# A change to a kernel

A Trainium2 kernel in Tile. Each change is traced through the code before it is run; then its result is given, and at the end why.

## The inputs

From the reference program:

~~~python
D_MODEL = 1024
BATCH = 1
SEQ = 2048
DEPTH = 1
MIX_WIDTH = D_MODEL
SB_WIDTH = D_MODEL // 2
SB_HEADS = 8
SB_HEAD_DIM = SB_WIDTH // SB_HEADS
POOL_WIDTH = MIX_WIDTH - SB_WIDTH
POOL_WINDOWS = (2, 4, 8, 16)
POOL_GROUPS = len(POOL_WINDOWS)
POOL_GROUP_DIM = POOL_WIDTH // POOL_GROUPS
IN_WIDTH = 3 * SB_WIDTH + POOL_WIDTH
D_FF = -(-8 * D_MODEL // (3 * 256)) * 256
Q_BLOCK = 128
N_MOD = 6
EPS = 1e-6
kernel_name = "hybrid_stickbreak_pool_block"
_drawn_inputs = setup_inputs
def setup_inputs(seed: int = 0) -> dict:
    key = jax.random.key(seed)
    ks = jax.random.split(key, 16)
    f32 = jnp.float32
    def nrm(k, shape, fan_in):
        return jax.random.normal(k, shape, f32) * fan_in ** -0.5
    def gain(k):
        return 1.0 + 0.05 * jax.random.normal(k, (DEPTH, D_MODEL), f32)
    return {
        "x": jax.random.normal(ks[0], (BATCH, SEQ, D_MODEL), f32),
        "c": jax.random.normal(ks[1], (BATCH, D_MODEL), f32),
        "w_cond": nrm(ks[2], (DEPTH, D_MODEL, N_MOD * D_MODEL), D_MODEL),
        "b_cond": 0.01 * jax.random.normal(ks[3], (DEPTH, N_MOD * D_MODEL), f32),
        "g_mix_pre": gain(ks[4]),
        "g_mix_post": gain(ks[5]),
        "w_in": nrm(ks[6], (DEPTH, D_MODEL, IN_WIDTH), D_MODEL),
        "w_pool": nrm(ks[7], (DEPTH, POOL_GROUPS, POOL_GROUP_DIM, POOL_GROUP_DIM), POOL_GROUP_DIM),
        "pool_scale": 1.0 + 0.1 * jax.random.normal(ks[8], (DEPTH, POOL_WIDTH), f32),
        "w_out": nrm(ks[9], (DEPTH, MIX_WIDTH, D_MODEL), MIX_WIDTH),
        "g_ffn_pre": gain(ks[10]),
        "g_ffn_post": gain(ks[11]),
        "w_gate": nrm(ks[12], (DEPTH, D_MODEL, D_FF), D_MODEL),
        "w_up": nrm(ks[13], (DEPTH, D_MODEL, D_FF), D_MODEL),
        "w_down": nrm(ks[14], (DEPTH, D_FF, D_MODEL), D_FF),
    }
def setup_inputs(seed=0):
    import zlib
    import numpy as np
    out = dict(_drawn_inputs(seed))
    spreads = {}
    factors = {'b_cond': 3.724}
    for name, (base, spread) in spreads.items():
        noise = np.random.default_rng([zlib.crc32(name.encode()), seed]).standard_normal(out[name].shape)
        drawn = base * np.exp(spread * noise) if base else spread * noise
        out[name] = __import__('jax').numpy.asarray(drawn.astype(out[name].dtype))
    for name, factor in factors.items():
        out[name] = (out[name] * factor).astype(out[name].dtype)
    return out
~~~

## The kernel

This version passes the check below. Parts that the changes do not touch are left out, as marked.

~~~python
import itertools
from contextlib import ExitStack
import concourse.bass as bass
import concourse.tile as tile
from concourse import mybir
from concourse.masks import make_identity
from concourse._compat import with_exitstack
F32 = mybir.dt.float32
F32R = mybir.dt.float32r
AF = mybir.ActivationFunctionType
ALU = mybir.AluOpType
ET = mybir.EngineType
PSUM = bass.MemoryType.PSUM
DRAM = bass.MemoryType.DRAM
P = 128
S = 2048
D = 1024
KC = D // P
HK = KC // 2
# ... lines 20 to 23 left out
DFF = 2816
NF = DFF // P
TB = 512
NTB = S // TB
NT = S // P
# ... lines 29 to 35 left out
RB = PAIRS - 1
# ... lines 37 to 39 left out
def block_kernel(ctx, tc, x, c, w_cond, b_cond, g_mix_pre, g_mix_post, w_in, w_pool,
# ... lines 41 to 43 left out
    of = out[0]
    w_cond, w_in, w_out = w_cond[0], w_in[0], w_out[0]
    w_gate, w_up, w_down = w_gate[0], w_up[0], w_down[0]
    w_pool = w_pool[0]
    def raw(ap):
        return ap.bitcast(F32)
    def split(hi, lo, src, low=nc.vector):
        nc.scalar.copy(hi, src)
        low.tensor_tensor(lo, src, raw(hi), ALU.subtract)
    def rows(w):
        return w.rearrange("(kc p) n -> p kc n", p=P)
    def mm3(ps, terms, first=True, last=True):
        n = len(terms)
        for i, ((lh, ll), (rh, rl)) in enumerate(terms):
            nc.tensor.matmul(ps, lh, rh, start=first and i == 0, stop=False)
            nc.tensor.matmul(ps, lh, rl, start=False, stop=False)
            nc.tensor.matmul(ps, ll, rh, start=False, stop=last and i == n - 1)
    def open_pool(stack, name, bufs=1, side=None):
        kw = {"side": side} if side else {}
        return stack.enter_context(tc.tile_pool(name=name, bufs=bufs, reuse_waits="tile", **kw))
    dram = ctx.enter_context(tc.tile_pool(name="dram", bufs=1, space=DRAM))
    const = ctx.enter_context(tc.tile_pool(name="const", bufs=1))
    def dt(name, shape):
        return dram.tile(shape, F32, tag=name, name=name)
    qd = [[dt(f"qd{i}_{tb}", [2, P, TB]) for tb in range(NTB)] for i in range(4)]
    kd = [[dt(f"kd{i}_{tb}", [2, P, TB]) for tb in range(NTB)] for i in range(4)]
    vd = [dt(f"vd{i}", [TB, HEADS, P]) for i in range(NTB)]
    mtd = [dt(f"mtd{i}", [KC, P, TB]) for i in range(NTB)]
    mld = [dt(f"mld{i}", [HK, P, TB]) for i in range(NTB)]
    x1d = [dt(f"x1d{i}", [P, D]) for i in range(NT)]
# ... lines 74 to 80 stand in the diff
    gfd = dt("gfd", [P, D])
    ident = const.tile([P, P], F32, tag="ident", name="ident")
    make_identity(nc, ident)
    mhalf = const.tile([P, 1], F32, tag="mhalf", name="mhalf")
    nc.vector.memset(mhalf, -0.5)
    sumsq = const.tile([P, 2 * KC], F32, tag="sumsq", name="sumsq")
    mods = {n: const.tile([P, KC], F32, tag=n, name=n) for n in ("af", "bf")}
    mods["bm"], mods["am"] = sumsq[:, 0:KC], sumsq[:, KC:]
    def lay_out(pool, tags, pad):
        for tag, bufs, words in tags:
# ... lines 91 to 97 stand in the diff
        v = pool.tile([P, 1], F32, tag="rs_v", bufs=2, name=f"{name}_v")
        nc.vector.tensor_scalar(v, ss, 1.0 / D, EPS, ALU.mult, ALU.add)
        r = pool.tile([P, 1], F32, tag="rs_r", bufs=4, name=f"{name}_r")
        nc.gpsimd.tensor_tensor(r, v, mhalf, ALU.pow)
        return r
    def modulated_t(pool, new_ps, xs, a, b, name):
        for half in range(2):
            pt = new_ps(f"{name}_pt{half}")
# ... lines 106 to 112 stand in the diff
                    nc.scalar.activation(h32[:, j, :], pt[:, j * P:(j + 1) * P], AF.Identity,
                                         bias=b[:, kc:kc + 1], scale=a[:, kc:kc + 1])
                else:
                    nc.vector.tensor_scalar(h32[:, j, :], pt[:, j * P:(j + 1) * P],
                                            a[:, kc:kc + 1], b[:, kc:kc + 1], ALU.mult, ALU.add)
            yield slice(4 * half, 4 * half + 4), h32
    ph1 = ExitStack()
    order = ExitStack()
    order.enter_context(tc.manual_schedule(engines={ET.PE, ET.Activation, ET.DVE, ET.Pool}))
    psp = ctx.enter_context(tc.tile_pool(name="ps1", bufs=2, space=PSUM, reuse_waits="tile"))
    c1 = open_pool(ph1, "c1")
# ... lines 124 to 131 left out
    def bank_cycle(*tags):
        tags = itertools.cycle(tags)
        return lambda name: psum(next(tags), 1, name)
# ... lines 135 to 174 left out
        ps = t_ps(f"cp{part}")
# ... lines 176 to 182 left out
        hi, lo = (tokp.tile([P, D], F32R, tag=tag, name=f"gs{part}{tag}") for tag in ("xt", "xs"))
# ... lines 184 to 186 left out
        for _ in range(5):
            yield
        for half in range(2):
# ... lines 190 to 225 left out
        for _ in range(1 if part in (2, 5) else 6):
            yield
        if part in (2, 5):
# ... lines 229 to 235 left out
        for part in (2, 3, 4, 5):
# ... lines 237 to 243 left out
        for _ in end:
            yield
    def normed_rows(tb, j, xs=None):
# ... lines 247 to 250 left out
            xs = tokp.tile([P, D], F32, tag="xs", name=f"xs{tb}_{j}")
# ... lines 252 to 264 left out
    def tokens(tb, k, cols=slice(0, TB)):
# ... lines 266 to 271 left out
        ht[tb] = (pool.tile([P, KC, TB], F32R, tag="hi", name=f"hth{tb}"),
                  pool.tile([P, KC, TB], F32R, tag="lo", name=f"htl{tb}"))
    def put_tokens(tb, j, xs):
        hi, lo = ht[tb]
        cols = slice(j * P, (j + 1) * P)
        for kcs, h32 in modulated_t(tokp, t_ps, xs, mods["am"], mods["bm"], f"x{tb}_{j}"):
# ... lines 278 to 289 left out
        xs = normed_rows(tb, 0)
# ... lines 291 to 296 left out
        pool, tag, bufs = (tokp, "e", 2) if tb < 2 else (wst, "e", 1)
        both = pool.tile([P, 2, TB], F32R, tag=tag, bufs=bufs, name=f"{name}_{tb}")
# ... lines 299 to 312 left out
        def take():
            if m is None:
                nc.scalar.copy(u[:, 16:], ps)
            else:
                nc.scalar.mul(u[:, 16:], ps, 1.0 / win)
                nc.scalar.copy(m, ps)
            if tb == 2:
                nc.scalar.mul(u[:, 0:16], halo[g], 1.0 / win)
            else:
                nc.gpsimd.tensor_copy(u[:, 0:16], halo[g])
            nc.gpsimd.tensor_copy(halo[g], u[:, TB:TB + 16])
        yield take
        prev, step, ahead, n = u, 1, 1, 0
# ... lines 326 to 365 left out
    def chunk_load(chunk, th, pair=None, w32=None):
        kind, m = chunk
        nm = f"w{kind}{m}_{th}"
        if w32 is None:
            w32 = wst.tile([P, KC, P], F32, tag="w32", name=f"{nm}_32")
# ... lines 371 to 374 left out
        return [wsp.tile([P, KC, P], F32R, tag=f"w{n}", name=f"{nm}_{n}") for n in "hl"]
# ... lines 376 to 378 left out
    def chunk_lo(c, part, eng=nc.gpsimd):
        ks = slice(2 * part, 2 * part + 2)
        eng.tensor_tensor(c[2][:, ks, :], c[0][:, ks, :], raw(c[1][:, ks, :]), ALU.subtract)
    def chunk_split(c, part, eng=nc.gpsimd):
# ... lines 383 to 385 left out
        loaded = dict(enumerate(loaded))
        todo = {}
# ... lines 388 to 392 left out
        for at in sorted(at for at in todo if at < 0):
# ... lines 394 to 420 left out
        kind, m = chunk
# ... lines 422 to 450 left out
        done = [0] * len(sides)
        for n, _ in enumerate(main):
# ... lines 453 to 456 left out
        for ops, _, _ in sides:
# ... lines 458 to 461 left out
    early = [hb.tile([P, 4, D], F32, tag=tag, name=f"early_{tag}") for tag in ("hi", "lo")]
# ... lines 463 to 465 left out
    turned = hc.tile([P, KC, TB], F32, tag="hi", name="turned")
    wcs = hc.tile([P, 4, 2, TB], F32, tag="lo", name="wcs")
    loaded = []
# ... lines 469 to 472 left out
    halves = [slice(half * TB, (half + 1) * TB) for half in range(2)]
# ... lines 474 to 478 left out
    ready = [row_load(0, j) for j in range(4)]
# ... lines 480 to 499 left out
        for half in range(2):
# ... lines 501 to 509 left out
    def columns(ps, src, first=0, by=None, start=None):
        by = ones[0:src.shape[0], 0:1] if by is None else by
# ... lines 512 to 516 left out
        both, rest = (t.rearrange("p (m k) -> p m k", m=2)[:, :, ks] for t in (sumsq, colv[:, 0:2 * KC]))
# ... lines 518 to 522 left out
    def modulate(tb, kc, src, lows=()):
        hi, lo = tokens(tb, kc)
        a, b = mods["am"][:, kc:kc + 1], mods["bm"][:, kc:kc + 1]
        h32 = tokp.tile([P, TB], F32, tag="h32", bufs=4, name=f"h{tb}_{kc}")
        nc.scalar.activation(hi, src, AF.Identity, bias=b, scale=a)
# ... lines 528 to 531 left out
        for low in lows:
# ... lines 533 to 549 left out
        ps = first_ps[n, tb]
        for some in parts:
# ... lines 552 to 569 left out
    loaded.append(chunk_load(chunks[2], 0, [tokp.tile([P, KC, P], F32R, tag="xs", name=f"third{n}") for n in "hl"], new_acc(1).rearrange("p (k n) -> p k n", k=KC)))
    late_pieces = [piece_load(1, kc) for kc in range(KC)]
    ht[1] = [hb.tile([P, 2, HK, TB], F32R, tag="hi", name="ht1a")]
# ... lines 573 to 578 left out
    for part in range(2):
# ... lines 580 to 607 left out
        for some in blocks:
# ... lines 609 to 623 left out
    ps1 = psum("w0", 1, "am_columns1")
# ... lines 625 to 630 left out
    columns(ps1, acc, start=False)
# ... lines 632 to 640 left out
    loaded.append(chunk_load(chunks[3], 0, [tokp.tile([P, KC, P], F32R, tag="xt", name=f"fourth{n}") for n in "hl"]))
    loaded.append(chunk_load(chunks[4], 0, ()))
    load_ahead()
    ht[1].append(hc.tile([P, 2, HK, TB], F32R, tag="lo", name="ht1b"))
# ... lines 645 to 662 left out
    spare = hc.tile([P, 4, D], F32, tag="hi", name="spare")
    bias_load(2)
    rest = rest_of_cond()
# ... lines 666 to 681 left out
        for _ in rest:
# ... lines 683 to 705 left out
            wp.append([pool.tile([P, P], F32R, tag=f"wp{n}{g}", bufs=1, name=f"wp{n}{g}") for n in "hl"])
# ... lines 707 to 713 left out
        w32 = hc.tile([P, KC, TB], F32, tag="hi", name="wo32")
        parts = hc.tile([P, 2, 4, TB], F32R, tag="lo", name="wo_parts")
        jobs = [(k, half) for k in (4, 5, 6, 7, 0, 1, 2, 3) for half in range(2)]
        def load(i):
            k, half = jobs[i]
            nc.sync.dma_start(w32[:, i % KC], w_out[k * P:(k + 1) * P, half * TB:(half + 1) * TB])
# ... lines 720 to 725 left out
        for _ in range(6):
# ... lines 727 to 747 left out
        for part in range(4):
# ... lines 749 to 824 left out
        wh = att.tile([P, TB], F32R, tag="wth", bufs=4, name=f"wth{nm}")
        wl = att.tile([P, TB], F32R, tag="wtl", bufs=4, name=f"wtl{nm}")
# ... lines 827 to 831 left out
        first = sc == tb and b == 0
# ... lines 833 to 870 left out
    for _ in range(START // 2):
        next(fill)
    taken = START // 2
    begin = psum("z2", 1, "begin")
    nc.vector.memset(begin, 0.0)
    nc.vector.tensor_copy(begin[:, TB - P:], ident)
    z_ps, t_ps, av_ps, mm_only = bank_cycle(*('z0', 'z1')), bank_cycle(*('w0', 'w1', 'a1')), bank_cycle(*('a0',)), bank_cycle(*('mm',))
    steps = [(u, i) for u in units for i in range(4)]
    def wo_load():
        nonlocal wo_next
# ... lines 881 to 889 stand in the diff
            m32, parts = wst.tile([P, KC, P], F32, tag="w32", name=f"m32_{T}"), (slice(0, KC),)
        else:
            if not m32s:
                m32s.append(op0.tile([P, KC, P], F32, tag="w32", name="m32"))
            m32, parts = m32s[0], (slice(0, HK), slice(HK, KC))
        if T in SEQUENCE[:2]:
            if not l32s:
                both = wst.tile([P, 2, TB], F32R, tag="e", bufs=1, name="l32s")
                l32s.extend(raw(both[:, n]).rearrange("p (k t) -> p k t", k=HK) for n in range(2))
            l32 = l32s.pop(0)
# ... lines 900 to 909 left out
        mh = wsp.tile([P, KC, P], F32R, tag="wh", name=f"mh_{T}")
        ml = wsp.tile([P, KC, P], F32R, tag="wl", name=f"ml_{T}")
        for half in range(2):
# ... lines 913 to 915 left out
    def mix_products(T, mh, ml):
        pss = []
        for nh in range(2):
            cs2 = slice(nh * TB, (nh + 1) * TB)
            pss.append(f_ps(f"mix{T}_{nh}"))
            for k in range(KC):
                mm3(pss[nh], [((mh[:, k, :], ml[:, k, :]), (wo[k][0][:, cs2], wo[k][1][:, cs2]))],
                    first=k == 0, last=k == KC - 1)
# ... lines 924 to 936 left out
    waiting = []
    spent = 0.0
    for n in range(len(steps) + OFF):
        late_values = len(waiting) > LAG and waiting[0][0][1] == waiting[0][0][2] and waiting[0][1] == 0
        if len(waiting) > LAG and not late_values:
            values_step(*waiting.pop(0))
# ... lines 943 to 953 left out
        if late_values:
            values_step(*waiting.pop(0))
# ... lines 956 to 962 left out
        for pool, here in ((hb, not wo and taken >= HB_FREE), (ha, len(wo) == 4 and fill is None)):
            if here:
                hi, lo = (pool.tile([P, 4, D], F32R, tag=tag, name=f"wo_{pool.name}{tag}")
# ... lines 966 to 984 left out
    order.close()
    ph1.close()
    ring = open_pool(ctx, "ring", bufs=RB)
    SBT = S // 2
    NTS = SBT // P
    HF = NF // 2
    used = [0]
    def operand(name):
        used[0] += 1
        pool = fx if fx is not None and used[0] % (RB + 1) == 0 else ring
        return [pool.tile([P, TB], F32R, tag=f"w{n}", bufs=1 if pool is fx else RB, name=f"{name}_{n}") for n in "hl"]
# ... lines 996 to 1007 stand in the diff
    gm = op.tile([P, D], F32, tag="gm", bufs=1, name="gm")
    nc.sync.dma_start(gm, gmd)
    def after_mix(T):
        pss = mixed.pop(T)
        if T == SEQUENCE[-1]:
# ... lines 1013 to 1018 left out
        halves = [slice(nh * TB, (nh + 1) * TB) for nh in range(2)]
# ... lines 1020 to 1030 left out
    def ffn_rows(T, xt, x1):
        s2 = op.tile([P, 1], F32, tag="s2", name=f"s2_{T}")
        nc.scalar.activation(xt, x1, AF.Square, accum_out=s2)
        r2 = rstd_of(op, s2, f"fr{T}")
        if T != SEQUENCE[-1]:
            nc.vector.tensor_scalar_mul(xt, x1, r2)
            return xt
        def scale():
            xs = ft("gf", f"x1s{T}", (P, D))
            nc.vector.tensor_scalar_mul(xs[:, 0:TB], x1[:, 0:TB], r2)
            nc.scalar.mul(xs[:, TB:], x1[:, TB:], r2)
            return xs
        return scale
# ... lines 1044 to 1079 stand in the diff
        turn_back = sb == 1 and j == 0
        def load():
            if kind == "g":
                w32 = ring.tile([P, 2, KC, P], F32, tag="w32", bufs=1, name=f"{name}_32")
                w32 = [w32[:, i] for i in range(2)]
            else:
                w32 = [ft(f"w32{i}", f"{name}_32{i}", (P, KC, P)) for i in range(2)]
            for i, f in enumerate((j, j + HF)):
                (nc.scalar if turn_back else nc.sync).dma_start(w32[i], rows(src)[:, :, f * P:(f + 1) * P])
            st["a11"], st["a12"], st["s1"], st["a22"] = quarters(w32)
        def s3():
            st["s3"] = ft("sr", f"{name}_s3")
            nc.gpsimd.tensor_tensor(st["s3"], st["a11"], st["s1"], ALU.subtract)
        def s1():
            nc.gpsimd.tensor_tensor(st["s1"], st["s1"], st["a22"], ALU.add)
        def s2():
            st["s2"] = ft("sr", f"{name}_s2")
            nc.gpsimd.tensor_tensor(st["s2"], st["s1"], st["a11"], ALU.subtract)
        def s4():
# ... lines 1099 to 1141 stand in the diff
            s = ss[i, tb] = ft("s", f"s{sb}_{j}_{i}{tb}")
            nc.vector.tensor_tensor(s, ps, rest, ALU.add)
            nc.scalar.activation(s, s, AF.Silu)
        def keep(n, s):
            nc.sync.dma_start(ga[sb][n][:, j, :], s)
        def take_up(i, tb, ps, rest):
            s = ss[i, tb]
            u = ft("cu", f"cu{sb}_{j}_{i}{tb}")
            nc.vector.tensor_tensor(u, ps, rest, ALU.add)
            nc.gpsimd.tensor_tensor(s, s, u, ALU.mult)
            if (i, tb) != (0, 1):
                keep({(0, 0): "a11", (1, 1): "a22", (1, 0): "a12"}[i, tb], s)
                return
            a11, a12, a22 = ss[0, 0], ss[1, 0], ss[1, 1]
            s3, s2, s4 = (ft("gs", f"g{n}{sb}_{j}") for n in ("s3", "s2", "s4"))
            def sums():
                for n, t, x, y, op in (("s3", s3, a11, s, ALU.subtract), ("s1", s, s, a22, ALU.add),
                                       ("s2", s2, s, a11, ALU.subtract), ("s4", s4, a12, s2, ALU.subtract)):
                    nc.gpsimd.tensor_tensor(t, x, y, op)
                    keep(n, t)
                    yield
            if j == HF - 1:
                slow.append(sums())
                return
# ... lines 1166 to 1177 stand in the diff
            eng.tensor_tensor(t, x, y, op)
            yield n, t
    def down_sums(j):
        st = []
        def load():
            for i, n0 in ((j, 0), (j, TB), (j + HF, 0), (j + HF, TB)):
                st.append(ft("tr", f"wd{i}_{n0}"))
                nc.sync.dma_start(st[-1], w_down[i * P:(i + 1) * P, n0:n0 + TB])
            st.append(combine(nc.gpsimd, *st))
        def one():
            n, t = next(st[4])
            nc.sync.dma_start(td[n][:, j, :], t)
        return [load] + [one] * 4
    def raw_tokens(tags, sb, i):
        r = []
        for n, tag in enumerate(tags):
            t = ft(tag, f"hs{sb}_{i}_{n}", (P, HK, P))
            half, k = n % 2, n // 2 * HK
# ... lines 1196 to 1249 stand in the diff
    def down(sb, dn):
        st = {}
        slots = ["s"] * 4 + ["u2", "u2", "u3", "u3"]
        wd_rows = w_down.rearrange("(i j p) n -> i p j n", p=P, i=2)
        quads = []
        def start():
            st["gf"] = gf = ft("gf", f"gf{sb}", (P, D))
            nc.sync.dma_start(gf, gfd)
            st["ss"] = sumsq.rearrange("p (r h) -> p r h", h=2)
            for n in ("v", "u"):
                st[n] = [ft(slots.pop(0), f"y{sb}_{n}{i}") for i in range(HK)]
        def add_block(ps, i, j, g, w):
            cols = slice(i * P, (i + 1) * P)
            mm3(ps, [((g[0][:, cols], g[1][:, cols]), w)], first=j == 0, last=j == HF - 1)
        def phase(n, a, b, parts, held=0):
            if b[0] == "b":
                src = wd_rows[b[1] == "2"][:, :, (b[2] == "2") * TB:][:, :, 0:TB]
            else:
                src = td[b]
            ph = {}
            QF = 3 if n == "p1" else 4
            def chunk(j):
# ... lines 1272 to 1276 left out
                        t = ring.tile([P, 4, TB], F32, tag="w32", bufs=1, name=f"g{name}")
# ... lines 1278 to 1283 left out
                def load_w():
                    ph["w", j] = t = ft("tr", f"w{name}")
                    nc.sync.dma_start(t, src[:, j, :])
                def split_gw():
                    pairs = []
                    for kind, s in (("g", ph["gq", j // QF][j % QF // 2][:, j % QF % 2, :]), ("w", ph["w", j])):
                        pair = operand(f"{kind}{name}")
                        split(*pair, s)
                        pairs.append(pair)
# ... lines 1293 to 1299 stand in the diff
                if j % QF == 0:
                    s.ahead.append((5, load_g))
                s.ahead.append((5, load_w))
                if j == HF - 1:
                    s.take = [(1 + m + (i if n == "p3" and m < 2 else 2 * i), lambda i=i, f=f: f(i, ph["ps"][i]))
                              for i in range(HK) for m, f in enumerate(parts)]
                return s
            def held_load():
                for kind, rows_of in (("g", ga[sb][a]), ("w", src)):
                    ph[kind] = t = dn().tile([P, held, TB], F32, tag=f"{kind}k", bufs=1, name=f"{kind}k{sb}{n}")
                    nc.sync.dma_start(t, rows_of[:, HF - held:, :])
            def held_chunk(j):
                def split_gw():
                    ph[j] = [[dn().tile([P, TB], F32R, tag=f"{kind}k{l}", bufs=held, name=f"{kind}{sb}{n}_{j}{l}") for l in "hl"]
# ... lines 1314 to 1323 left out
            if held:
                def tail(i):
                    def mm():
                        for j in range(HF - held, HF):
                            add_block(ph["ps"][i], i, j, *ph[j])
                    total, weigh, bank, other = parts
                    if i == HK - 1:
                        after = [(i, total), (i - 1, bank), (i, weigh), (i - 1, other), (i, bank), (i, other)]
                    else:
                        after = [(i - 1, other)] * (i > 0) + [(i, total)] + [(i - 1, bank)] * (i > 0) + [(i, weigh)]
# ... lines 1334 to 1340 left out
        def half_done(t, row, half, junk, eng=nc.gpsimd):
            square(t, row, half, junk)
            eng.tensor_tensor(t, t, st["gf"][:, half * TB:(half + 1) * TB], ALU.mult)
# ... lines 1344 to 1358 left out
        def store(row, half, src, queue):
            T = sb * NTS + row
            queue.dma_start(of[T * P:(T + 1) * P, half * TB:(half + 1) * TB], src)
        def last_finish(row, half, t, src, cut, queue=nc.sync):
# ... lines 1363 to 1369 left out
        def finish(row, c):
            r = st["ss"][:, row, 0:1]
            T = sb * NTS + row
# ... lines 1373 to 1423 left out
        def last_parts(kind, half, row):
# ... lines 1425 to 1431 left out
                nc.vector.tensor_tensor(ps, ps, st["gf"][:, half * TB:(half + 1) * TB], ALU.mult)
            def bank(i, ps):
# ... lines 1434 to 1444 left out
        for n, a, b, parts in (
                ("p1", "a11", "b11", [p1]),
                ("p2", "a12", "b21", [p2, lambda i, ps: first_half_done(i, ps)]),
                ("p6", "s2", "t2", [p6]),
                ("p7", "s3", "t3", [p7]),
                ("p5", "s1", "t1", [p6, p5, p5_done]),
                ("p4", "a22", "t4", p4_parts),
                ("p3", "s4", "b22", p3_parts)):
            r += phase(n, a, b, parts, HELD if sb and n == "p3" else 0)
        r[0].ahead.append((0, start))
# ... lines 1455 to 1481 stand in the diff
            ahead.setdefault(max(n - k, -1), []).append(do)
    split_to = 0
    def split_up_to(n):
        nonlocal split_to
        while split_to < len(steps) and sum(s.pairs for s in steps[n:split_to + 1]) <= PAIRS:
            steps[split_to].split()
            split_to += 1
            if split_to == 4 and n == 0:
                add_last_x(*last_rows)
# ... lines 1491 to 1501 stand in the diff
                last_x.append(m32s[0].rearrange("p k t -> p (k t)"))
                nc.sync.dma_start(last_x[0], xf[T * P:(T + 1) * P, :])
# ... lines 1504 to 1509 stand in the diff
                if tag == "w320":
# ... lines 1511 to 1518 stand in the diff
        if len(late) > 1:
            put_h2(*late.pop(0))
# ... lines 1521 to 1534 stand in the diff
    def next_side():
        nonlocal side
# ... lines 1537 to 1543 stand in the diff
            do()
        s.ps = s.mm()
# ... lines 1546 to 1557 stand in the diff
        for k, do in s.take:
            takes.setdefault(n + k, []).append(do)
    for n in sorted(takes):
        for do in takes[n]:
            do()
    order2.close()
    dnst.close()
_INS = ["x", "c", "w_cond", "b_cond", "g_mix_pre", "g_mix_post", "w_in", "w_pool", "pool_scale",
        "w_out", "g_ffn_pre", "g_ffn_post", "w_gate", "w_up", "w_down"]
# ... lines 1567 to 1582 left out
~~~

## The check

Each version is built for the chip and then run in the instruction-level simulator with its race detector on. The run must end, and the outputs must be finite and agree with the reference within bounds. A version can fail by a data race, a semaphore race, a deadlock, NaN or inf, wrong values, a read of memory that it has not written, or a refusal by the build. The simulator fills memory that was never written with NaN and refuses most reads of bytes that still belong to an earlier tile. Tile gives a tile its slot at its first write; tiles of one tag take their slots in the order in which the code first writes them, while other ready work may be reordered; a deadlock over slots is found when the kernel is built.

## Change 1, to the kernel above

~~~diff
--- before.py
+++ after.py
@@ -74,7 +74,8 @@
     h2d = [dt(f"h2d{i}", [P, KC, P]) for i in range(NT)]
     ga = [{n: dt(f"ga{sb}{n}", [P, NF // 2, TB]) for n in ("a11", "a12", "s1", "s2", "s3", "s4", "a22")} for sb in range(2)]
     f0d = [dt(f"f0d{i}", [P, TB]) for i in range(NT // 2)]
-    lated = {n: [dt(f"late{n}{i}", [P, 4, P]) for i in range(4)] for n in ("t1", "t4")}
+    lated = [dt(f"late{i}", [P, 4, P]) for i in range(4)]
+    pd = [dt(f"pd{sb}", [P, NF // 2, 4, TB]) for sb in range(2)]
     td = {n: dt(f"td{n}", [P, NF // 2, TB]) for n in ("t1", "t2", "t3", "t4")}
     wod = [dt(f"wod{k}", [2, P, D]) for k in range(KC)]
     gmd = dt("gmd", [P, D])
@@ -91,7 +92,7 @@
             pool.tile([P, words], F32, tag=tag, bufs=bufs, name=f"first_{tag}")
         pool.tile([P, pad], F32, tag="pad", bufs=1, name="pad")
     lay_out(const, (), 48)
-    fx = None
+    fx = op = None
     def ft(tag, name, shape=(P, TB)):
         return fx.tile(list(shape), F32, tag=tag, bufs=FT[tag], name=name)
     def rstd_of(pool, ss, name):
@@ -106,7 +107,7 @@
             for j in range(4):
                 kc = 4 * half + j
                 nc.tensor.transpose(pt[:, j * P:(j + 1) * P], xs[:, kc * P:(kc + 1) * P], ident)
-            h32 = ft("tr", f"{name}_h{half}", (P, 4, P)) if pool is fx else pool.tile([P, 4, P], F32, tag="h32", bufs=4, name=f"{name}_h{half}")
+            h32 = ft("tr", f"{name}_h{half}", (P, 4, P)) if pool is fx else pool.tile([P, 4, P], F32, tag="h32", bufs=8 if pool is op else 4, name=f"{name}_h{half}")
             for j in range(4):
                 kc = 4 * half + j
                 if half:
@@ -881,9 +882,13 @@
         for l in range(2):
             nc.sync.dma_start(raw(wo[wo_next][l]), wod[wo_next][l])
         wo_next += 1
-    SEQUENCE = [sb * NT // 2 + half * 4 + i for sb in range(2) for i in range(4) for half in range(2)]
+    SEQUENCE = [0, 1, 8, 9, 2, 10, 3, 11, 4, 12, 5, 13, 6, 14, 7, 15]
     mixed = {}
-    f_ps = bank_cycle("mm", "z0", "z1", "z2", "w0", "w1", "a0", "a1")
+    BANKS = ("mm", "z0", "z1", "z2", "w0", "w1", "a0", "a1")
+    def banks(*order):
+        return bank_cycle(*(BANKS[i] for i in order))
+    f_ps = banks(*range(8))
+    low_ps = None
     def mix_load(T):
         tb, cols = T // 4, slice((T % 4) * P, (T % 4 + 1) * P)
         if T in SEQUENCE[:2]:
@@ -996,12 +1001,54 @@
     def new_ops(pool, sb, names):
         return {n: (pool.tile([P, HK, TB], F32R, tag=f"{n}h", bufs=1, name=f"{n}h{sb}"),
                     pool.tile([P, HK, TB], F32R, tag=f"{n}l", bufs=1, name=f"{n}l{sb}")) for n in names}
-    EARLY = ("b11", "b21", "t2", "t3")
-    LATE = ("t1", "t4", "b22")
-    def put(ops, n, cols, src, low=nc.vector):
-        split(ops[n][0][:, :, cols], ops[n][1][:, :, cols], src, low)
+    MAIN = ("t2", "t3", "t1", "t4", "b22")
+    def split_by_bank(hi, lo, src):
+        if low_ps is None:
+            return split(hi, lo, src)
+        nc.scalar.copy(hi, src)
+        n = 1
+        for d in src.shape[1:]:
+            n *= d
+        both = low_ps("rounded")[:, 0:n]
+        if len(src.shape) == 3:
+            both = both.rearrange("p (a b) -> p a b", a=src.shape[1])
+        nc.scalar.copy(both, raw(hi))
+        nc.vector.tensor_tensor(lo, src, both, ALU.subtract)
+    def put(pair, cols, src, by=split):
+        by(*(t[:, :, cols] for t in pair), src)
+    def inner_tiles(p, pool, *names):
+        r = {}
+        for n in names:
+            if n == "y22":
+                t = pool.tile([P, 2, 2, TB], F32R, tag=n, bufs=1, name=f"{n}{p}")
+                r[n] = (t[:, 0], t[:, 1])
+            else:
+                r[n] = tuple(pool.tile([P, HK, TB], F32R, tag=f"{n}{l}", bufs=1, name=f"{n}{p}{l}") for l in "hl")
+        return r
+    def inner_sums(y, i, low, high, by):
+        cols = slice(i * P, (i + 1) * P)
+        put(y["ya"], cols, low, by)
+        yield
+        put(y["y22"], cols, high[:, 2:4], by)
+        yield
+        (x11, x21), (x12, x22) = ((t[:, 0:2], t[:, 2:4]) for t in (low, high))
+        nc.vector.tensor_tensor(x11, x12, x11, ALU.subtract)
+        nc.gpsimd.tensor_tensor(x12, x22, x12, ALU.subtract)
+        yield
+        nc.gpsimd.tensor_tensor(x22, x22, x11, ALU.subtract)
+        nc.gpsimd.tensor_tensor(x21, x21, x22, ALU.subtract)
+        yield
+        yield
+        put(y["v32"], cols, high, by)
+        yield
+        put(y["v14"], cols, low, by)
+        yield
+    def pair_of(pool, tag, name):
+        return tuple(pool.tile([P, HK, TB], F32R, tag=f"{tag}{l}", bufs=1, name=f"{name}{l}") for l in "hl")
     h2st, b22st = ExitStack(), ExitStack()
-    ops = new_ops(open_pool(h2st, "ops0"), 0, EARLY)
+    ops, ys, opools = {}, {}, {}
+    opools["0"] = open_pool(h2st, "ops0")
+    ys["p1"] = inner_tiles("p1", opools["0"], "ya", "v14", "v32", "y22")
     op2st = ExitStack()
     op = open_pool(op2st, "op2", bufs=2)
     op0 = open_pool(op2st, "op0")
@@ -1044,36 +1091,99 @@
     def add_last_x(xt, x1):
         nc.vector.tensor_tensor(x1, x1, xt, ALU.add)
         nc.sync.dma_start(x1d[SEQUENCE[-1]], x1)
-    held_rows = {}
+    held_rows, waiting_sums = {}, []
     def put_h2(T, xs, pool=None):
-        i, second = T % NTS % HK, T % NTS >= HK
-        cols = slice(i * P, (i + 1) * P)
-        for kcs, h32 in modulated_t(pool or op, f_ps, xs, mods["af"], mods["bf"], f"f{T}"):
+        for ready in waiting_sums:
+            for _ in ready:
+                pass
+        waiting_sums.clear()
+        i = T % NTS
+        for kcs, h32 in modulated_t(pool or op, low_ps or f_ps, xs, mods["af"], mods["bf"], f"f{T}"):
             nc.sync.dma_start(h2d[T][:, kcs, :], h32)
-            if T >= NTS:
-                continue
-            low_k = kcs.start == 0
-            if not second:
-                n = "b11" if low_k else "b21"
-                put(ops, n, cols, h32)
-                held_rows[n] = h32
-            elif low_k:
-                held_rows["b12"] = h32
-            else:
-                t3, t2 = held_rows["b12"], held_rows["b11"]
-                nc.vector.tensor_tensor(t3, h32, t3, ALU.subtract)
-                put(ops, "t3", cols, t3)
-                nc.vector.tensor_tensor(t2, t3, t2, ALU.add)
-                put(ops, "t2", cols, t2)
-                for n, t in (("t1", h32), ("t4", held_rows["b21"])):
-                    nc.gpsimd.tensor_tensor(t, t, t2, ALU.subtract)
-                    nc.sync.dma_start(lated[n][i], t)
+            if i < HK and kcs.start == 0:
+                if T < NTS:
+                    held_rows[i] = h32
+                else:
+                    waiting_sums.append(inner_sums(ys["p1"], i, held_rows[i], h32, split))
     steps = []
     class Step:
         def __init__(self, pairs, split, mm, take=()):
             self.pairs, self.split, self.mm, self.take, self.ahead = pairs, split, mm, list(take), []
     def quarters(w32):
         return [w32[i][:, k:k + HK, :].rearrange("p k n -> p (k n)") for i in (0, 1) for k in (0, HK)]
+    def rows_of(src, k0, f):
+        return rows(src)[:, k0:k0 + HK, f * P:(f + 1) * P]
+    def inner(q, j):
+        p = f"p{q + 1}"
+        name = f"{p}_{j}"
+        st = {}
+        def load():
+            m = HF * q + j
+            if m == 0 or m != 1 and (2 * HF - 1 - m) % 3 == 2:
+                w = ring.tile([P, 2, KC, P], F32, tag="w32", bufs=1, name=f"{name}_32").rearrange("p i k n -> p (i k n)")
+                st["g"], st["u"] = w[:, 0:TB], w[:, TB:2 * TB]
+                if m == 0:
+                    st["s12"], st["s34"] = w[:, 2 * TB:3 * TB], w[:, 3 * TB:]
+            else:
+                w = ft(f"w32{int(m == 1 or (2 * HF - 1 - m) % 3 == 0)}", f"{name}_32", (P, 2, TB))
+                st["g"], st["u"] = w[:, 0], w[:, 1]
+            for n, src in (("g", w_gate), ("u", w_up)):
+                nc.sync.dma_start(st[n].rearrange("p (k n) -> p k n", k=HK), rows_of(src, q * HK, j))
+        half = TB // 2
+        one, two = slice(0, half), slice(half, TB)
+        def sum_tile(n):
+            if n not in st:
+                st[n] = ft("sr", f"{name}_{n}")
+            return st[n]
+        def s12():
+            t, g, u = sum_tile("s12"), st["g"], st["u"]
+            nc.gpsimd.tensor_tensor(t[:, one], u[:, one], u[:, two], ALU.add)
+            nc.gpsimd.tensor_tensor(t[:, two], t[:, one], g[:, one], ALU.subtract)
+        def s34():
+            t, g, u = sum_tile("s34"), st["g"], st["u"]
+            nc.gpsimd.tensor_tensor(t[:, one], g[:, one], u[:, one], ALU.subtract)
+            nc.gpsimd.tensor_tensor(t[:, two], g[:, two], st["s12"][:, two], ALU.subtract)
+        def step(w, part, v, vpart, bank, after, split_first=True):
+            def split_w():
+                if split_first:
+                    pair = operand(f"{name}_{w}")
+                    cols = two if w == "u" else slice(0, TB)
+                    split_by_bank(*(t[:, cols] for t in pair), st[w][:, cols])
+                    st[w + "r"] = [x.rearrange("p (k n) -> p k n", k=HK) for x in pair]
+            def mm():
+                st[bank] = (e_ps if bank in "de" else p_ps)(f"{bank}{name}")
+                (wh, wl), (th, tl) = st[w + "r"], ys[p][v]
+                mm3(st[bank], [((wh[:, 2 * part + k, :], wl[:, 2 * part + k, :]), (th[:, 2 * vpart + k, :], tl[:, 2 * vpart + k, :]))
+                               for k in range(2)])
+            return Step(1, split_w, mm, [(1, do) for do in after])
+        def keep(kind, sb, t):
+            nc.sync.dma_start(pd[sb][:, j, 2 * q + kind, :], t)
+        def done(kind, sb, ps, rest):
+            t = ft("s", f"{name}_c{kind}{sb}")
+            nc.vector.tensor_tensor(t, ps, rest, ALU.add)
+            keep(kind, sb, t)
+        def take_p1():
+            st["p1"] = ft("p1", f"p1{name}")
+            nc.scalar.copy(st["p1"], st["a"])
+        def take_p5():
+            st["u4"] = ft("u4", f"u4{name}")
+            nc.scalar.copy(st["u4"], st["e"])
+        def take_p6():
+            st["u2"] = ft("u2", f"u2{name}")
+            nc.vector.tensor_tensor(st["u2"], st["f"], st["p1"], ALU.add)
+            nc.gpsimd.tensor_tensor(st["u4"], st["u4"], st["u2"], ALU.add)
+        def take_p7():
+            st["u3"] = ft("u3", f"u3{name}")
+            nc.vector.tensor_tensor(st["u3"], st["h"], st["u2"], ALU.add)
+        r = [step("g", 0, "ya", 0, "a", [take_p1]),
+             step("s12", 0, "v14", 0, "e", [take_p5]),
+             step("s12", 1, "v32", 1, "f", [take_p6], False),
+             step("g", 1, "ya", 1, "b", [lambda: done(0, 0, st["b"], st["p1"])], False),
+             step("s34", 0, "v32", 0, "h", [take_p7, lambda: done(1, 1, st["e"], st["u3"])]),
+             step("u", 1, "v14", 1, "i", [lambda: done(1, 0, st["i"], st["u3"])]),
+             step("s34", 1, "y22", 0, "d", [lambda: done(0, 1, st["d"], st["u4"])], False)]
+        r[0].ahead = [(9, load), (5, s12), (4, s34)]
+        return r
     def matrix(kind, src, sb, j, take):
         name = f"{kind}{sb}_{j}"
         st = {}
@@ -1099,43 +1209,57 @@
             st["s4"] = ft("sr", f"{name}_s4")
             nc.gpsimd.tensor_tensor(st["s4"], st["a12"], st["s2"], ALU.subtract)
         def plus(tag, ps, rest):
-            t = ft("tr" if turn_back else tag, f"{tag}{name}")
+            t = ft("tr" if turn_back else "gs" if tag == "u4" and kind == "u" and sb == j == 0 else tag, f"{tag}{name}")
             nc.vector.tensor_tensor(t, ps, rest, ALU.add)
             return t
-        def take_p1(ps):
-            st["p1"] = ft("tr" if turn_back else "cu" if sb == j == 0 and kind == "u" else "p1", f"p1{name}")
-            nc.scalar.copy(st["p1"], ps)
+        def first_two():
+            return (px[sb, j][:, n + int(kind == "u")] for n in (0, 2))
         def take_p6(ps):
-            st["u2"] = plus("u2", ps, st["p1"])
+            st["u2"] = plus("u2", ps, next(first_two()))
         def take_p7(ps):
             st["u3"] = plus("u3", ps, st["u2"])
         def take_p5(ps):
             take(1, 1, ps, st["u3"])
             st["u4"] = plus("u4", ps, st["u2"])
-        def step(w, t, after):
+        def step(w, t, after, late=1):
             def split_w():
                 h, l = operand(f"{name}_{w}")
-                split(h, l, st[w])
+                (split if turn_back else split_by_bank)(h, l, st[w])
                 st[w + "r"] = [x.rearrange("p (k n) -> p k n", k=HK) for x in (h, l)]
             def mm():
-                st["ps"] = ps = f_ps(f"{t}_{name}")
+                st["ps", w] = ps = g_ps(f"{t}_{name}")
                 (wh, wl), (th, tl) = st[w + "r"], ops[t]
                 mm3(ps, [((wh[:, k, :], wl[:, k, :]), (th[:, k, :], tl[:, k, :])) for k in range(HK)])
                 return ps
             s = Step(1, split_w, mm)
-            s.take = [(1, lambda: after(s.ps))]
+            s.take = [(late, lambda: after(st["ps", w]))]
             return s
-        r = [step("a11", "b11", take_p1),
-             step("a12", "b21", lambda ps: take(0, 0, ps, st["p1"])),
-             step("s2", "t2", take_p6),
+        r = [step("s2", "t2", take_p6),
              step("s3", "t3", take_p7),
              step("s1", "t1", take_p5),
-             step("a22", "t4", lambda ps: take(1, 0, ps, st["u3"])),
+             step("a22", "t4", lambda ps: take(1, 0, ps, st["u3"]), 4 if turn_back else 1),
              step("s4", "b22", lambda ps: take(0, 1, ps, st["u4"]))]
-        short = 3 if turn_back and kind == "g" else 5
-        r[0].ahead = [(5 if short == 3 else 8, load), (short, s3), (short, s1),
-                      (short - 1, s2), (-4 if sb == j == 0 else 1, s4)]
+        r[0].take.append((2 if turn_back else 1, lambda: take(0, 0, *first_two())))
+        if turn_back:
+            r.insert(0, r.pop(3))
+            r[0].ahead = [(5, load), (3, s3), (3, s1), (2, s2), (1, s4)] if kind == "g" else [(7, load), (5, s3), (5, s1), (4, s2), (3, s4)]
+        elif sb == j == 0:
+            r[0].ahead = [(12, load), (9, s3), (9, s1), (8, s2), (6, s4)] if kind == "g" else [(9, load), (5, s3), (5, s1), (5, s2), (4, s4)]
+        elif sb == 0 and j == 1 and kind == "g":
+            r[0].ahead = [(7, load), (6, s3), (6, s1), (5, s2), (4, s4)]
+        else:
+            r[0].ahead = [(11, load), (9, s3), (9, s1), (8, s2), (7, s4)]
         return r
+    px = {}
+    def first_products_load(sb, j):
+        if sb:
+            t = opools["1"].tile([P, 4, TB], F32, tag="px", bufs=2, name=f"px1_{j}")
+        elif j == 0:
+            t = opools["0"].tile([P, 4, TB], F32, tag="y22", bufs=1, name="px0_0")
+        else:
+            t = opools["0b"].tile([P, 4, TB], F32, tag=("v32l", "v32h")[j % 2], bufs=1, name=f"px0_{j}")
+        px[sb, j] = t
+        nc.sync.dma_start(t, pd[sb][:, j])
     def gate_up(sb, j):
         ss = {}
         def take_gate(i, tb, ps, rest):
@@ -1166,12 +1290,8 @@
             for _ in sums():
                 pass
         g, u = matrix("g", w_gate, sb, j, take_gate), matrix("u", w_up, sb, j, take_up)
-        r = g[:2] + u[:2] + g[2:4] + u[2:4] + g[4:] + u[4:] if sb == j == 0 else g + u
-        if sb == 0 and j > 0:
-            for i, at in [(j - 1, {HF - 2: 7, HF - 1: 1}.get(j, 10))] + [(j, 9)] * (j == HF - 1):
-                for n, op in zip((8, 5, 4, 2, 0), down_sums(i)):
-                    r[at].ahead.append((n, op))
-        return r
+        g[0].ahead.insert(0, (6, lambda: first_products_load(sb, j)))
+        return g[:3] + u[:3] + g[3:] + u[3:] if sb == j == 0 else g + u
     def combine(eng, b11, b12, b21, b22):
         for n, t, x, y, op in (("t3", b12, b22, b12, ALU.subtract), ("t2", b11, b12, b11, ALU.add),
                                ("t1", b22, b22, b11, ALU.subtract), ("t4", b21, b21, b11, ALU.subtract)):
@@ -1196,54 +1316,76 @@
             nc.sync.dma_start(t, h2d[sb * NTS + half * HK + i][:, k:k + HK, :])
             r.append(t)
         return r
-    def late_operands():
-        slots = ["tr"] * 4 + ["gs"] * 3 + ["u4"] + ["s"] * 4
-        todo = [(n, i) for n in ("b22", "t1", "t4") for i in range(HK)]
-        loaded = []
-        def load():
-            if len(loaded) < len(todo):
-                n, i = todo[len(loaded)]
-                t = ft(slots[len(loaded) % len(slots)], f"{n}{i}_raw", (P, HK, P))
-                nc.sync.dma_start(t, lated[n][i] if n in lated else h2d[HK + i][:, HK:KC, :])
-                loaded.append(t)
-        def puts():
-            def b22(low, *cols):
-                for i in cols:
-                    hi, lo = (t[:, :, i * P:(i + 1) * P] for t in ops["b22"])
-                    if low:
-                        nc.vector.tensor_tensor(lo, loaded[i], raw(hi), ALU.subtract)
-                    else:
-                        nc.scalar.copy(hi, loaded[i])
-            b22(False, *range(HK))
+    def second_operands():
+        def load(i):
+            r = []
+            for T, tag in ((i, "gs"), (NTS + i, "cu")):
+                r.append(ft(tag, f"y{T}_raw", (P, HK, P)))
+                nc.sync.dma_start(r[-1], h2d[T][:, HK:KC, :])
+            return r
+        yield
+        yield
+        yield
+        nxt = load(0)
+        put_h2(*late.pop(0), fx)
+        yield
+        yield
+        yield
+        ys["p2"] = inner_tiles("p2", opools["0r"], "ya")
+        ys["p2"].update(inner_tiles("p2", opools["0b"], "v14", "v32", "y22"))
+        yield
+        for i in range(HK):
+            now, nxt = nxt, load(i + 1) if i + 1 < HK else None
             yield
-            b22(True, 0, 1)
-            yield
-            yield
-            for n in ("t1", "t4"):
-                for m in range(HK):
-                    put(ops, n, slice(m * P, (m + 1) * P), loaded[todo.index((n, m))])
+            for _ in inner_sums(ys["p2"], i, *now, split_by_bank):
                 yield
-                if n == "t1":
-                    b22(True, 2, 3)
+                yield
+    def main_operands():
+        for n, tag in (("t2", "ya"), ("t3", "v14"), ("t1", "v32")):
+            ops[n] = pair_of(opools["0"], tag, n)
+        tags = ["gs"] * 3 + ["gf"]
+        raw = raw_tokens(tags, 0, 0)
+        yield
+        yield
+        yield
+        for i in range(HK):
+            cols = slice(i * P, (i + 1) * P)
+            for n, t in combine(nc.gpsimd, *raw):
+                yield
+                if n == "t4":
+                    nc.sync.dma_start(lated[i], t)
+                else:
+                    put(ops[n], cols, t, split_by_bank)
+                yield
+            if i + 1 < HK:
+                raw = raw_tokens(tags, 0, i + 1)
+                for _ in range(3):
                     yield
-            yield
-            put_h2(*late.pop(0), fx)
-            yield
-        for _ in slots:
-            load()
-        return puts
+    def rest_operands():
+        ops["b22"] = pair_of(opools["0r"], "ya", "b22")
+        ops["t4"] = pair_of(opools["0b"], "v14", "t4")
+        loaded = {}
+        for n, tags in (("b22", ("gs", "gs", "gs", "gf")), ("t4", ["tr"] * 4)):
+            for i, tag in enumerate(tags):
+                t = loaded[n, i] = ft(tag, f"{n}{i}_raw", (P, HK, P))
+                nc.sync.dma_start(t, lated[i] if n == "t4" else h2d[HK + i][:, HK:KC, :])
+        yield
+        yield
+        for n in ("b22", "t4"):
+            for i in range(HK):
+                put(ops[n], slice(i * P, (i + 1) * P), loaded[n, i])
+                if i % 2:
+                    yield
     def token_operands():
         raw = raw_tokens(["sr"] * 4, 1, 0)
         yield
         for i in range(HK):
             cols = slice(i * P, (i + 1) * P)
-            b11, b12, b21, b22 = raw
-            for n, t in (("b11", b11), ("b21", b21), ("b22", b22)):
-                put(ops, n, cols, t)
-                yield
+            put(ops["b22"], cols, raw[3])
+            yield
             for n, t in combine(nc.gpsimd, *raw):
                 yield
-                put(ops, n, cols, t)
+                put(ops[n], cols, t)
             if i + 1 < HK:
                 raw = raw_tokens(["sr"] * 4, 1, i + 1)
                 yield
@@ -1293,7 +1435,7 @@
                     ph[j] = pairs
                 def mm():
                     if j == 0:
-                        ph["ps"] = [f_ps(f"dn{sb}{n}_{i}") for i in range(HK)]
+                        ph["ps"] = [d_ps[sb](f"dn{sb}{n}_{i}") for i in range(HK)]
                     for i in range(HK):
                         add_block(ph["ps"][i], i, j, *ph[j])
                 s = Step(2, split_gw, mm)
@@ -1455,27 +1597,48 @@
         return r
     dnst = ExitStack()
     pools = {}
+    p_ps, e_ps = banks(2, 3, 0, 1), banks(4, 5)
+    g_ps = banks(4, 2, 3, 0, 1, 5)
+    d_ps = banks(6, 7, 3, 0, 1, 5, 4, 2), banks(4, 2, 1, 5, 6, 7, 3, 0)
     def halves():
         def switch():
             nonlocal ops, h2st
             h2st.close()
             b22st.close()
             h2st = ExitStack()
-            ops = new_ops(open_pool(h2st, "ops1"), 1, EARLY + LATE)
+            opools["1"] = open_pool(h2st, "ops1")
+            ops = new_ops(opools["1"], 1, MAIN)
         def last():
             h2st.close()
             pools[1] = open_pool(dnst, "dn1")
-        r = []
+        def back(first):
+            nonlocal g_ps, low_ps
+            g_ps, low_ps = (banks(1, 5, 4, 2, 6), None) if first else (banks(7, 3, 0, 1, 5, 6), banks(4, 2))
+        r, at, left = [], {}, []
+        for q in range(2):
+            at[second_operands if q == 0 else main_operands] = len(r)
+            for j in range(HF):
+                s = inner(q, j)
+                r += s[:1] + left + s[1:6]
+                left = s[6:]
+        at[rest_operands] = len(r) - 2
+        for i in range(HF):
+            for n, op in zip((0, 4, 6, 8, 10), down_sums(i)):
+                r[16 + 12 * i + n].ahead.append((0, op))
         for sb in range(2):
             for j in range(HF):
-                r += gate_up(sb, j)
+                s = gate_up(sb, j)
+                if sb and j < 2:
+                    s[0].ahead.append((0 if j == 0 else 5, lambda j=j: back(j == 0)))
+                r += s[:1] + left + s[1:]
+                left = []
             d = down(sb, lambda sb=sb: pools[sb])
             d[0].ahead.insert(0, (0, last if sb else switch))
             if sb == 0:
-                ops1_at = len(r) + 1
+                at[token_operands] = len(r) + 1
             r += d
-        return r, ops1_at
-    steps, ops1_at = halves()
+        return r, {n: f for f, n in at.items()}, at[rest_operands] + 14
+    steps, sides, DENSE = halves()
     ahead = {}
     for n, s in enumerate(steps):
         for k, do in s.ahead:
@@ -1491,11 +1654,11 @@
     late, last_x = [], []
     def produce(T):
         nonlocal fx, split_to
+        if T == SEQUENCE[-2]:
+            ahead[-1].pop(0)()
         if T == SEQUENCE[-1]:
-            ahead[-1].pop(0)()
-            while split_to < 2:
-                steps[split_to].split()
-                split_to += 1
+            steps[0].split()
+            split_to = 1
         if T not in mixed:
             parts = mix_split(*mix_add(*mix_load(T)))
             if T == SEQUENCE[-1]:
@@ -1504,6 +1667,8 @@
             for _ in mix_products(*parts):
                 pass
         if T == SEQUENCE[-1]:
+            for _ in range(2):
+                ahead[-1].pop(0)()
             hts.close()
             fx = open_pool(ctx, "fx", side="right")
             for tag, bufs in FT.items():
@@ -1511,8 +1676,8 @@
                     for l in "hl":
                         fx.tile([P, TB], F32R, tag=f"w{l}", bufs=1, name=f"first_w{l}")
                 fx.tile([P, D if tag in ("gf", "w320", "w321") else TB], F32, tag=tag, bufs=bufs, name=f"first_{tag}")
-            ahead[-1].pop(3)()
-            ops.update(new_ops(open_pool(b22st, "opsr", side="right"), 0, LATE[2:]))
+            ahead[-1].pop(0)()
+            opools["0r"] = open_pool(b22st, "opsr", side="right")
     for n, T in enumerate(SEQUENCE[:-1]):
         late.append((T, ffn_rows(T, *after_mix(T))))
         produce(SEQUENCE[n + 1])
@@ -1521,14 +1686,14 @@
     order2 = ExitStack()
     order2.enter_context(tc.manual_schedule(engines={ET.PE, ET.Activation, ET.DVE, ET.Pool}))
     last_rows, last_scale = after_mix(SEQUENCE[-1]), []
+    low_ps = banks(6, 7)
     def end_of_rows(n):
         if n == 0:
             put_h2(*late.pop(0))
-        if n == 1:
+        if n == 2:
             late.append((SEQUENCE[-1], last_scale[0]()))
             op2st.close()
-            ops.update(new_ops(open_pool(h2st, "ops0b"), 0, LATE[:2]))
-    sides = {0: late_operands(), ops1_at: token_operands}
+            opools["0b"] = open_pool(h2st, "ops0b")
     takes, side, slow = {}, None, []
     for do in ahead.pop(-1):
         do()
@@ -1537,7 +1702,7 @@
         if slow:
             if next(slow[0], 0) == 0:
                 slow.pop()
-        elif side is not None and (n < HF or n % 2) and next(side, 0) == 0:
+        elif side is not None and (n < DENSE or n % 2) and next(side, 0) == 0:
             side = None
     for n, s in enumerate(steps):
         for do in ahead.get(n, []):
@@ -1546,12 +1711,11 @@
         end_of_rows(n)
         split_up_to(n)
         if n in sides:
+            for _ in side or ():
+                pass
             side = sides[n]()
         if n == 0:
-            next(side)
             last_scale.append(ffn_rows(SEQUENCE[-1], *last_rows))
-        if n == 2:
-            next_side()
         for do in takes.pop(n, []):
             do()
         next_side()
~~~

### Trace

1. Hunks in order.
- DRAM: `lated` becomes four tiles; `pd[sb]` is added.
- `op = None` is set early, and the `h32` tag of `op` goes to 8 buffers.
- `SEQUENCE` is reordered; `banks`, `low_ps`, `split_by_bank`, `inner_tiles` and `inner_sums` are new.
- Pool "ops0" holds `ya`, `v14`, `v32`, `y22`.
- `put_h2` queues inner sums.
- `inner` adds 7 steps for each of 22 (q, j). `matrix` drops two products and reads `px` instead.
- Side generators `second_operands`, `main_operands` and `rest_operands` are new, and `token_operands` is shortened.
- Bank cycles `p_ps`, `e_ps`, `g_ps`, `d_ps`, `back`, the `ahead[-1]` pops and the opening of "ops0b" change.

2. Algebra of `inner`. Take A = [g1 g2; u1 u2], with B columns being the two token blocks. `s12` gives S1 = u1+u2 and S2 = S1-g1. `s34` gives S3 = g1-u1 and S4 = g2-S2. `inner_sums` leaves x11 = T1, x12 = T3, x22 = T2 and x21 = B21-T2 = -T4. `v32` is (T3, T2) and `v14` is (T1, -T4).
- Steps: g1·B11; S1·T1; S2·T2; g2·B21; S3·T3; u2·(-T4); S4·B22. Sums: C11 = a+b, C22 = U3+e, C21 = U3+i, C12 = U4+d.
- These are the right Winograd sums with the right signs. `ya` and `y22` are put before x is overwritten.

3. Does `pd` index match? `keep` writes index `2 * q + kind`; `first_two` reads `n + int(kind == "u")` for n = 0, 2, so both q for one kind. q = 0 is rows 0:4 (a11·b11) and q = 1 is rows 4:8 (a12·b21), with f = j. It matches.

4. Step indices. For m ≥ 1, g sits at 7m-1, the previous `left` at 7m, s12 at 7m+1 and 7m+2, g' at 7m+3, s34 at 7m+4, u at 7m+5. Inner length is 153, plus one left at 154.
- `ahead[-1]` is load0, s12_0, s34_0, load1. `produce` pops load0 at `SEQUENCE[-2]`, splits step 0, pops s12 and s34 (whose storage is already in the ring `w32` tile), then load1 once `fx` exists. The order is right.

5. Does any split come before its sum? PAIRS is on a left-out line. In the first mixed pair, u has s2 five steps ahead of its first step; with PAIRS = 6 the split also comes five ahead, and `ahead` runs first. The turned-back g has s2 at -2; two down steps of 2 pairs plus 2 make 6, so the split is at -2, after `ahead`. Inner s12 is at -5 and its step at +2, split at -3. Everything fits 6, and smaller values too.

6. Operand slots: PAIRS pairs, counted here as if in rotation. For 6, the pair of g (last read 7m+3) would in that count be reused by the next s34 (7m+11), split at 7m+6. s34 (last read 7m+7) would be reused by g at 7m+13, split at 7m+8. With 5 the splits land at 7m+4 and 7m+8, also after the last reads. No cycle.

7. `w32` slots: m=0 ring, 1 w321, 2 w320, 3 w321, 4 ring. Load m is at 7m-10. m=3 loads at 11, after m=1's u split at 7 or 8. The last, m=21, is in w321 with its split at 147 (PAIRS 6); matrix u loads at 157-9 = 148. Even with 5 only the SP load would wait for an ACT read that does not need it.

8. `h32` with 8 slots: T=0 takes 1,2; T=1 3,4; T=8 5,6; T=9 7,8. The sums of i=0 are emitted at the start of T=9's put, those of i=1 at the start of T=2's. Counted in order, T=2 would reuse slots 1,2 and T=10 would reuse 3,4, both after the reads. i=3 is drained at T=4.

9. Bytes per partition. ops0 before: 4 × 16 KiB = 64. Now 16+16+16+8 = 56, and `h32` grows by 4 × 2 = 8, so 64 again. After op2 closes: before 64+16+32 = 112; now 56+16+40 = 112. ops1: before 112, now 80 + 16 of `px` = 96. No growth.

10. `second_operands` starts at n=0. Three yields, then at n=3 it pops `late`, filled by `end_of_rows(2)`; "ops0b" opens there too, and tiles are taken at n=6. Each i costs 15 yields, so it ends near 67, before 76, when step g reads `ys["p2"]`.
- `main_operands`: 3 + 41 yields from 76, ending near 120. It writes over p1's `ya`, `v14`, `v32`, whose last reads are at 75 or earlier; step 77 reads `y22` only.
- `rest_operands` from 151: b22 puts at 153-154 and t4 at 155-156. Readers are at 160 (t4) and 161 (b22). p2's `ya` ends at 150 and `v14` at 152.

11. `px` slots. `px0_0` goes into ops0's `y22` at 147, last read at 77. `px0_1` goes into `v32h` of ops0b at 158, last read at 151. Both are 8 KiB. sb=1 uses "ops1", opened by `switch` in down(0).

12. PSUM. e is read twice, the second time at 7m+5 (n=152 for m=21); e and d alternate on banks 4 and 5. The next e allocates at 7m+8. `p_ps` tiles are read one step later, with four banks. Down sb 0 ends its seventh phase on 6,7,3,0, and `back` starts on 1,5,4,2,6. Turned a22 in bank 1 is read at +4 and bank 1 returns at +5. `low_ps` gets 4 and 2 at +5, after reads at +3 and +4. Tags order the rest.

13. `split_by_bank`: ACT writes an fp32 bank and DVE subtracts one PSUM input from an SBUF input; one PSUM input is what the Trainium skill's PSUM page permits for VectorE. The Pool sums touch SBUF only. The half-width "u" pair writes columns 256:512 and `part` 1 reads exactly those.

14. Turned order: the a22 take at +4 needs u3 from step +2, taken at +3. At +4 its take is listed before s1's. `take_up(0, 1)` comes last, with ss[0,0], ss[1,0] and ss[1,1] set. `u4` of the first u uses "gs", since g's u4 lives until 162.

15. `combine` feeds t3, t2, t1, and t4 to `lated[i]`. In `token_operands` b22 is put before t1 overwrites it. FT's counts for `cu`, `gs`, `sr` and `s` are left out, so their slack cannot be formed.

16. Weighing: no fault is found. The riskiest access is the reuse of ops0/ops0b slots for main operands and `px`; the tile release plus the step numbers in steps 10 and 11 close it. Remaining risk is in unseen FT counts and in the precision of the second Winograd level. The forecast is a pass.

Verdict before the run: it passes the check (chance of passing: 80 in 100).

### Result

The version passed the check. It also gave the right result on a Trainium2 chip.

## Why change 1 passed

A near version deadlocked:

~~~text
DeadlockException: Deadlock detected!
Tile b223_raw_15757 (needed by I-15758, InstDMACopy from kernel.py::1371) is waiting for a slot of tag 'gf' of pool 'fx' (bufs=1); all of that tag's slots are held by u4p2_10_15713.
Tile g0_1_32_15891 (needed by I-15892, InstDMACopy from kernel.py::1198) is waiting for a slot of tag 'w32' of pool 'ring' (bufs=1); all of that tag's slots are held by g0_0_32_15571.
Tile u0_1_321_15924 (needed by I-15926, InstDMACopy from kernel.py::1198) is waiting for a slot of tag 'w321' of pool 'fx' (bufs=1); all of that tag's slots are held by u0_0_321_15687.
[cut]
~~~

From that version to this one:

~~~diff
--- before.py
+++ after.py
@@ -1167,5 +1167,5 @@
             nc.scalar.copy(st["p1"], st["a"])
         def take_p5():
-            st["u4"] = ft("gf" if q else "u4", f"u4{name}", (P, (1 + q) * TB))[:, 0:TB]
+            st["u4"] = ft("u4", f"u4{name}")
             nc.scalar.copy(st["u4"], st["e"])
         def take_p6():
@@ -1344,5 +1344,5 @@
         for n, tag in (("t2", "ya"), ("t3", "v14"), ("t1", "v32")):
             ops[n] = pair_of(opools["0"], tag, n)
-        tags = ["gs"] * 3 + ["u4"]
+        tags = ["gs"] * 3 + ["gf"]
         raw = raw_tokens(tags, 0, 0)
         yield
~~~

The easiest place to break is the single slot of `gf` in `fx` (bufs=1, from the message). `rest_operands` loads its fourth `b22` tile there. It starts at step 151, and its fourth `next`, at step 154, emits `put(ops[n], ..., loaded[n, i])` for i = 2 and 3.

In the near version, `u4p2_10` sat in `gf`. Its last reader is `done(0, 1, st["d"], st["u4"])`. That is the last inner step, placed at 154 by `r += s[:1] + left + s[1:]`, so its take runs at 155. ACT and DVE are under `manual_schedule`. The put at 154 needs `b223_raw`, whose slot is freed only by a DVE add emitted after it: a cycle. The message names the pair, "b223_raw ... held by u4p2_10". The waits on the two `w32` tags are likely consequences.

Here `st["u4"] = ft("u4", f"u4{name}")` keeps that tile out of `gf`. The earlier `gf` user, the fourth raw tile under `["gs"] * 3 + ["gf"]`, has its last reads by about step 120. The deciding rule, that a slot waits for its holder's release while these engines keep code order, comes from the message and the code.

The trace in hindsight. The forecast was right, but no step checked the tag that matters. Step 10 timed `rest_operands` (puts at 153-154) and step 4 placed the left step at 154, yet neither compared the `gf` tile with the holders of that slot. Step 16 named the ops and `px` slots as riskiest instead.

Step 12 is false in "bank 1 returns at +5": `back(False)` runs at +5 before that step's `mm`, so the banks are 7, 3, 0, 1 and bank 1 returns at +8. The conclusion stands.

Steps 5 and 6 rested on a guessed PAIRS, and step 15 left the FT counts open. The result settles that the real counts suffice and that the two-level sums are accurate enough, in the simulator and on the chip.

To carry over. When a change moves short-lived tiles onto a one-slot tag in a manually ordered schedule, compare the step of the holder's last read with the first compute step that needs the next tile of that tag, including steps carried over past a loop's end.
